# A change to a kernel

A Trainium2 kernel in raw Bass. Each change is traced through the code before it is run; then its result is given, and at the end why.

## The inputs

From the reference program:

~~~python
D_MODEL = 1024
BATCH = 1
SEQ = 256
DEPTH = 1
DEC_BATCH = 8
DEC_SEQ = 1
PAST_LEN = 1024
PAGE_SIZE = 128
HEAD_DIM = 64
A_HEADS = 8
A_WIDTH = A_HEADS * HEAD_DIM
A_DECAY_RANK = 64
A_ICLR_RANK = 64
A_GATE_RANK = 128
A_GN_EPS = 64e-5
B_HEADS = 8
B_KV_HEADS = 2
B_GROUP = B_HEADS // B_KV_HEADS
B_WIDTH = B_HEADS * HEAD_DIM
KV_WIDTH = B_KV_HEADS * HEAD_DIM
CMP_BLOCK = 32
CMP_HIDDEN = 128
SEL_BLOCK = 64
SEL_RATIO = SEL_BLOCK // CMP_BLOCK
TOP_N = 16
WINDOW = 512
Q_BLOCK = 128
FORCE_SCORE = 1e4
N_BUCKETS = 32
MAX_EXACT = N_BUCKETS // 2
MAX_DISTANCE = 1024
N_EXPERTS = 32
TOP_K = 4
D_FF = 1024
SWIGLU_ALPHA = 1.702
SWIGLU_LIMIT = 7.0
MOE_CHUNK = 128
NORM_EPS = 1e-6
NEG_INF = -1e30
A_COLS = (A_WIDTH, A_WIDTH, A_WIDTH, A_DECAY_RANK, A_ICLR_RANK, A_GATE_RANK)
A_PROJ = 3 * A_WIDTH + A_DECAY_RANK + A_ICLR_RANK + A_GATE_RANK
B_PROJ = B_WIDTH + 6 * KV_WIDTH + 3 * B_HEADS
GATE_PROJ = 2 * D_MODEL
MIX_COLS = (A_PROJ, B_PROJ, GATE_PROJ)
~~~

The reference program's inputs, by name, type and shape:

~~~text
x_prompt: float32 [1, 256, 1024]
x_sample: float32 [8, 1, 1024]
cache_cmp_kv: float32 [1, 80, 128, 2, 2, 64]
cache_sel_kv: float32 [1, 80, 128, 2, 2, 64]
state_win_kv: float32 [1, 8, 512, 2, 2, 64]
state_rwkv: float32 [1, 8, 8, 64, 64]
state_rwkv_shift: float32 [1, 8, 1792]
page_table: int32 [8, 8]
norm_attn: float32 [1, 1024]
w_in: float32 [1, 1024, 5144]
mu_shift: float32 [1, 1792]
w0: float32 [1, 512]
w_decay_up: float32 [1, 64, 512]
a0: float32 [1, 512]
w_iclr_up: float32 [1, 64, 512]
w_gate_up: float32 [1, 128, 512]
k_k: float32 [1, 512]
k_a: float32 [1, 512]
r_k: float32 [1, 8, 64]
ln_x_w: float32 [1, 512]
ln_x_b: float32 [1, 512]
pe_cmp_k: float32 [1, 32, 64]
pe_cmp_v: float32 [1, 32, 64]
w_cmp_k1: float32 [1, 2048, 128]
w_cmp_k2: float32 [1, 128, 64]
w_cmp_v1: float32 [1, 2048, 128]
w_cmp_v2: float32 [1, 128, 64]
rel_bias: float32 [32, 8]
w_br_a: float32 [1, 512, 1024]
w_br_b: float32 [1, 512, 1024]
w_out: float32 [1, 1024, 1024]
norm_ffn: float32 [1, 1024]
w_router: float32 [1, 1024, 32]
b_router: float32 [1, 32]
w_up: float32 [1, 32, 1024, 2048]
b_up: float32 [1, 32, 2048]
w_down: float32 [1, 32, 1024, 1024]
b_down: float32 [1, 32, 1024]
norm_final: float32 [1024]
~~~

## The kernel

This version passes the check below. Parts that the changes do not touch are left out, as marked.

~~~python
import math
from contextlib import ExitStack
import numpy as np
import concourse.bass as bass
from concourse import mybir
F32 = mybir.dt.float32
BF16 = mybir.dt.bfloat16
I32 = mybir.dt.int32
U32 = mybir.dt.uint32
ALU = mybir.AluOpType
ACT = mybir.ActivationFunctionType
AX = mybir.AxisListType.X
P = 128
# ... lines 14 to 23 left out
CH = 64
# ... lines 25 to 29 left out
NEXP, TOPK, FF = 32, 4, 1024
# ... lines 31 to 34 left out
MORE = 16
NCHUNK = NEXP + MORE
# ... lines 37 to 43 left out
def shape_constants():
# ... lines 45 to 51 left out
    masks = np.concatenate([np.eye(P), same / HD, same] + [np.tile(m, (2, 1)) for m in small], 1).astype(f)
# ... lines 53 to 56 left out
    bucket = np.where(dist < 16, dist, np.minimum(16 + (ratio * f(16)).astype(np.int32), 31))
# ... lines 58 to 74 left out
    tok = (P * np.arange(3)[None, :, None] + i[:, None, None]) + np.zeros((1, 1, TOPK), int)
    dest = np.stack([2 * tok + 1, 2 * (TOPK * tok + np.arange(TOPK)) + 1], -1).astype(f)
    pick = (np.arange(NEXP)[:, None] == np.arange(NEXP + 1)[None, :]).astype(f)
    return masks, carry, hot, cmp_seen, cols, samples, numbers, rank, dest, pick
def build(nc, a, o, scratch):
    ctx = ExitStack()
    with ctx:
# ... lines 82 to 91 left out
        def sb(stack, name, shape, dt=F32, side=None):
            return stack.enter_context(nc.sbuf_tensor(name, shape, dt, side=side))
        def at(name, shape, place, dt=F32):
            return nc.alloc_sbuf_tensor_at(name, shape, dt, offset=place)
# ... lines 96 to 106 left out
        psum = ctx.enter_context(nc.psum_tensor("bank", [P, 8, 512], F32))
        banks = [psum[:, i, :] for i in range(8)]
        masks = sb(ctx, "masks", [P, 3 * P + 11 * CH])
        ident, mean_m, ones_m = (masks[:, P * j:P * j + P] for j in range(3))
        id_m, low_m, up_m, upi_m, level0T_m, *level_m = (masks[:, 3 * P + CH * j:3 * P + CH * j + CH] for j in range(11))
        prm = sb(ctx, "prm", [P, NPRM])
        gain = sb(ctx, "ffn_gain", [P, D])
        R = {}
        after = P
        for name, cols_ in (("wr", KD * NEXP), ("num", 2 * P + 1), ("rk", 2 * P), ("br", NEXP), ("dest", 3 * TOPK * 2)):
            R[name] = masks[:, after:after + cols_]
            after += cols_
        R["wr"], R["rk"] = R["wr"].rearrange("p (c n) -> p c n", n=NEXP), R["rk"].rearrange("p (c n) -> p c n", n=P)
        R["dest"] = R["dest"].rearrange("p (t k j) -> p t k j", t=3, k=TOPK)
        R["in"] = sem("route_consts_in", True)
        R["gcol"] = sb(ctx, "gain_columns", [P, 4, 2])
        x = sb(ctx, "x", [P, 3, D])
        top_w = sb(ctx, "top_w", [P, 3, TOPK])
        src_row = sb(ctx, "src_row", [P, NCHUNK], U32)
        slot_tw = sb(ctx, "slot_tokens", [P, NCHUNK, 2])
# ... lines 127 to 129 left out
        PAIR = 4 * 4 * FF
        BASE = nc.sbuf_base
        LINE = 512
        DEAD = -(-(BASE + 4 * (NT - MT + 12) * T + 4 * 4 * HD) // LINE) * LINE
        SPARE = DEAD + 3 * PAIR
        SEL = SPARE + 21 * LINE
        TEMPS = SEL + 5 * PAIR
        pairs = [at(f"ring{i}", [P, 2, 2 * FF], z) for i, z in enumerate(
            [DEAD, DEAD + PAIR, DEAD + 2 * PAIR, SEL + 4 * PAIR] + [SEL + PAIR * i for i in range(4)])]
        ninth = at("ring_ninth", [P, 2, 2 * FF], TEMPS)
        ring_in = {2 * i: sem(f"ring_in{i}", True) for i in range(8)}
        def slot_of(k):
            return pairs[k // 2][:, k % 2, :]
        def upper_weights(sp, e, parts):
            for q in parts:
                sp.dma_start(pairs[q][:], a["w_up"][0][e, 256 * q:256 * q + 256, :].rearrange("(p c) n -> p c n", c=2)).then_inc(ring_in[2 * q], 16)
        def lower_weights(sp, e):
            for j in range(2):
                slot = 8 + 4 * e + 2 * j
                sp.dma_start(pairs[slot // 2][:], a["w_down"][0][e, 512 * j:512 * j + 512, :].rearrange("(p b c) n -> p b (c n)", b=2, c=2)).then_inc(ring_in[slot], 16)
        bias_rows, bias_picks = at("ex_bias", [2 * NEXP, 3 * FF], BASE + 16384), at("ex_pick", [2 * NEXP, NEXP + 1], BASE + 28672)
# ... lines 151 to 171 left out
        def cmp_piece(pool, p):
            src = a["cache_cmp_kv"][0].rearrange("n (q s r) a g d -> (n q s) (r a g d)", q=4, s=8)
            for t in range(2):
                pool.indirect_dma_start(C["raw"][p][:, t, :], None, src,
                                        bass.IndirectOffsetOnAxis(ap=C["idx"][:, p, t:t + 1], axis=0)).then_inc(C["raw_in"][p], 16)
        def cmp_weights(sp, dst, late, done, paced=False):
            for i, name in enumerate("kv"):
                for g, gs in enumerate(halves_of):
                    if paced and i + g:
# ... lines 181 to 189 stand in the diff
        def rwkv():
            C["w1"], C["w2"] = sb(front, "w_cmp1", [P, 2, 16, P]), sb(front, "w_cmp2", [P, 2, HD])
            C["idx"] = sb(front, "block_rows", [P, 8, 2], U32)
            C["gate_w"] = C["w1"][:].rearrange("p a b c -> p (a b c)").rearrange("p (r k n) -> p r k n", r=2, k=KD)
            C["gate_in"] = [sem(f"gate_w_in{i}", True) for i in range(2)]
            C["hT"] = sb(front, "hT", [P, KD, T])
            xf = x[:].rearrange("p a b -> p (a b)")
            late = gT[:].rearrange("p a b -> p (a b)")
            C["raw"] = [z.rearrange("p (t c) -> p t c", t=2) for z in (xf[:, 0:2048], late[:, 0:2048])]
# ... lines 199 to 202 left out
            C["sS"] = late[:, 2048:4096].rearrange("p (i j) -> p i j", j=HD)
# ... lines 204 to 218 left out
        def project(ps, ar, q, wc, av, br, vt, ktt, r, k, v):
            with nc.Block() as block, ExitStack() as st:
# ... lines 221 to 246 left out
                prmT, pv, hTp, hT_ok = sem("prm_turned"), sem("prev_turned"), sem("h_turned"), sem("h_ready")
# ... lines 248 to 261 left out
                def _(sp):
# ... lines 263 to 265 left out
                    sp.dma_start(masks[:], a["c_masks"]).then_inc(const_in, 16)
# ... lines 267 to 376 left out
                def _(dve):
# ... lines 378 to 401 left out
                    tt_(hT[:, :, TP:T], banks[7][:, NA_T * TS:(NA_T + KD) * TS].rearrange("p (k t) -> p k t", t=TS),
                        prm[:, PRM["norm_attn"]:PRM["norm_attn"] + KD].unsqueeze(2).to_broadcast([P, KD, TS]), ALU.mult).then_inc(hs_ok, 1)
# ... lines 404 to 459 left out
                    for p in range(8):
                        ts_(C["idx"][:, p, :], pages[:], 32.0, cols8[:, p:p + 1], ALU.mult, ALU.add).then_inc(C["idx_ok"], 1)
# ... lines 462 to 470 left out
                def _(pe):
# ... lines 472 to 475 left out
                    nc.tensor.transpose(banks[6][:, 0:NPRM], rows[:, :], ident[0:NPRM, 0:NPRM]).then_inc(prmT, 1)
# ... lines 477 to 566 left out
        def rwkv_chunks(ar, q, bk, wc, av, br, vt, ktt, r, v):
            with nc.Block() as block, ExitStack() as st:
# ... lines 569 to 706 left out
                def _(pe):
# ... lines 708 to 775 left out
                    def added(lo, lh, rh, start, ok):
# ... lines 777 to 1323 left out
        def attend_samples(sel, qg, yb, B1, sc_, sel_in, br_in):
            with nc.Block() as block, ExitStack() as st:
# ... lines 1326 to 1351 left out
                sexp, ptd, pte_a, pte_d, pv, y_ok, yt, ybt, ybe = (
                    sem("s_" + n) for n in ("exp", "p_turned", "pT_act", "pT_dve", "pv", "y_ready", "y_turned", "yb_turned", "yb_ready"))
# ... lines 1354 to 1396 left out
                def _(dve):
# ... lines 1398 to 1407 left out
                    for u in range(0, 20, 2):
# ... lines 1409 to 1416 left out
                        if u == 8:
# ... lines 1418 to 1420 left out
                            nc.vector.tensor_copy(sc4[:], sc[:][:, None, :].to_broadcast([P, 4, 32])).then_inc(cp_ok, 1)
# ... lines 1422 to 1468 left out
                def _(pe):
# ... lines 1470 to 1517 left out
                    for gi in range(6):
# ... lines 1519 to 1523 left out
                        if gi == 3:
                            pe.wait_ge(cp_ok, 1)
                            mmul(banks[3][:, 128:160], group, sc[:], start=True, stop=True)
                            nc.tensor.transpose(banks[3][:, 2 * P:3 * P], sc4[:].rearrange("p a b -> p (a b)"), ident).then_inc(impd, 1)
# ... lines 1528 to 1531 left out
                    for i in range(8):
                        mm = nc.tensor.transpose(banks[4 + i // 4][:, P * (i % 4):P * (i % 4) + P], ss[:, P * i:P * i + P], ident)
# ... lines 1534 to 1539 left out
                    for i in range(4):
                        mm = nc.tensor.transpose(banks[6][:, P * i:P * i + P], sw[:, P * i:P * i + P], ident)
# ... lines 1542 to 1556 left out
                    for g, gs in enumerate(halves_of):
                        mm = mmul(banks[3 + g][gs, 0:P], y[:], ident, start=True, stop=True)
                    mm.then_inc(yt, 1)
        def merge(sel, br_in):
            with nc.Block() as block, ExitStack() as st:
                mix = at("mixed", [P, KD, T], SPARE)
# ... lines 1563 to 1565 left out
                xT, part, fold, wr = M["xT"], M["part"], M["fold"], R["wr"]
# ... lines 1567 to 1571 left out
                root_w = at("table_of_root", [P, 1], TEMPS)
# ... lines 1573 to 1576 left out
                def _(sp):
# ... lines 1578 to 1583 left out
                    for dst, src in ((gain[:], bass.AP(a["norm_final"].tensor, 0, [[0, P], [1, D]])),
                                     (R["gcol"][:], a["norm_ffn"][0].rearrange("(q p c) -> p q c", q=4, c=2)),
                                     (R["br"], bass.AP(a["b_router"].tensor, 0, [[0, P], [1, NEXP]])),
                                     (R["wr"], a["w_router"][0].rearrange("(c p) n -> p c n", p=P)),
                                     (R["num"], a["c_numbers"]), (R["rk"], a["c_rank"]), (R["dest"], a["c_dest"])):
                        sp.dma_start(dst, src).then_inc(R["in"], 16)
# ... lines 1590 to 1598 left out
                def _(pool):
# ... lines 1600 to 1602 left out
                    pool.wait_ge(R["in"], 16 * 7)
# ... lines 1604 to 1606 left out
                def _(act):
                    nc.scalar.activation(root_w[:], ident[:, 0:1], ACT.Sqrt)
# ... lines 1609 to 1614 left out
                def _(dve):
                    step = stepper(dve, dve_chain)
                    tt_, stt = nc.vector.tensor_tensor, nc.vector.scalar_tensor_tensor
                    nc.vector.tensor_scalar(twice, ident, 2.0, None, ALU.mult).then_inc(twice_ok, 1)
                    nc.vector.memset(fold[:, NEXP:2 * NEXP], 1.0 / (NEXP * D))
                    for g in range(4):
                        gs = slice(NEXP * g, NEXP * g + NEXP)
                        nc.vector.tensor_copy(fold[gs, 0:NEXP], ident[gs, gs])
# ... lines 1623 to 1628 left out
                    dve.wait_ge(R["in"], 16 * 7)
                    tt_(wr[:], wr[:], prm[:, PRM["norm_ffn"]:PRM["norm_ffn"] + KD].unsqueeze(2).to_broadcast([P, KD, NEXP]), ALU.mult).then_inc(wr_ok, 1)
# ... lines 1631 to 1636 left out
                def _(pe):
# ... lines 1638 to 1668 left out
                    for m in range(KD):
                        gs = slice(NEXP * (m % 4), NEXP * (m % 4) + NEXP)
                        pe.wait_ge(sqd, m + 1)
                        mm = mmul(banks[3][gs, 0:T], R["rk"][:, 1, 0:NEXP], sqT[:, m, :], start=(m < 4), stop=(m >= 4))
                    mm.then_inc(partd, 1)
                    filled(banks[7], 1)
        B, S = {}, {}
        def expert_buffers():
            front.close()
            sb(moe, "ex_all", [P, (TEMPS - BASE) // 4])
            work = at("ex_work", [P, 8, 512], BASE)
            B["bias"], B["pick"] = bias_rows, bias_picks
            for name, shape, dt, place in (("pick_up", [2 * NEXP, SLOTS], F32, BASE + 28832), ("pick_down", [2 * NEXP, SLOTS], F32, BASE + 29088),
                                           ("si", [P, 1], U32, BASE + 29344), ("tw", [P, 2], F32, BASE + 29376),
                                           ("iota", [P, 3 * P], F32, SPARE), ("back", [P, 3 * P], F32, SPARE + 1536)):
                B[name] = at("ex_" + name, shape, place, dt)
            for i, name in enumerate(("h", "g", "lin", "sig", "y", "xg")):
                B[name] = work[:, i]
            for i, name in enumerate(("xT", "hT")):
                B[name] = work[:, 6 + i].rearrange("p (a b) -> p a b", a=4)
# ... lines 1689 to 1695 stand in the diff
            row_banks = [banks[i] for i in (0, 1, 2, 3, 7, 0)]
            xT, lparts, fold = M["xT"], M["part"], M["fold"]
            wr, br, num, rk, dest = (R[z] for z in ("wr", "br", "num", "rk", "dest"))
            ss, top_d = sb(st, "ffn_ss", [P, 3]), sb(st, "top_below", [P, 3, TOPK])
            lg = sb(st, "logits", [P, 3, NEXP])
            top, topi, topf = sb(st, "top8", [P, 3, 8]), sb(st, "top8_i", [P, 3, 8], U32), sb(st, "top8_f", [P, 3, 8])
# ... lines 1702 to 1705 left out
            tmp = sb(st, "route_tmp", [P, NEXP])
            part, slot, ocol, first = (sb(st, "rt_" + n, [P, 3, TOPK]) for n in ("part", "slot", "ocol", "first"))
            cell = at("cells", [P, 3, TOPK, 2, NEXP], SPARE + 3072)
            more_cell = at("more_cells", [P, 3, TOPK, 2, MORE], SPARE + 3072)
            ohr, xeq = at("one_hot_times", [P, 3, TOPK, NEXP], SPARE + 6144), at("extra_hit", [P, 3, TOPK, MORE], SPARE + 7680)
            own = at("first_rows", [P, 3, SLOTS], SPARE + 7680)
# ... lines 1712 to 1719 stand in the diff
            ss_ok, more_chain = Signal("ss_cleared"), Signal("rt_more_step")
            ms, root, h_ok, td, te, lgd, rkd = (sem("rt_" + n) for n in (
                "ms", "root", "h_ready", "turned", "x_ready", "logits", "ranks"))
            more_ok, more_tab, more_rows = (sem("rt_more_" + n) for n in ("cells", "table", "rows"))
            own_ok, first_d, first_ok = (sem("rt_first_" + n) for n in ("pick", "summed", "rows"))
            rst_ok, msd, asg_ok, mxr, ex, cell_ok, tab = (sem("rt_" + n) for n in (
                "rms_ready", "mean_squares", "assigned_ready", "below_ready", "exp", "cells_ready", "table"))
            def sp_routes(sp):
                sp.wait_ge(S["routes_done"], 1)
                sp.dma_start(ninth[:], a["w_up"][0][1, 0:256, :].rearrange("(p c) n -> p c n", c=2)).then_inc(S["ninth_in"], 16)
            def act_routes(act):
                act.wait_ge(ms, 2)
                nc.scalar.activation(ss[:], ss[:], ACT.Sqrt).then_inc(root, 1)
                nc.scalar.activation(warm[:], ident[:, 0:1], ACT.Exp)
                def rows_out(i):
# ... lines 1735 to 1740 left out
                    if i % 2:
                        t0 = TILES[t][0]
                        act.wait_ge(h_ok, i + 1)
                        act.dma_start(scratch["h"][t0:t0 + n, :], h[0:n, t, :]).then_inc(S["rows_stored"], 16)
# ... lines 1745 to 1752 left out
            def dve_routes(dve):
# ... lines 1754 to 1771 left out
                tt_(top_d[:], top[:, :, 0:TOPK], top[:, :, 0:1].to_broadcast([P, 3, TOPK]), ALU.subtract).then_inc(mxr, 1)
                step(nc.vector.tensor_copy(topf[:], topi[:]))
                step(tt_(oh[:], num[:, 0:NEXP].unsqueeze(1).unsqueeze(1).to_broadcast([P, 3, TOPK, NEXP]), topf[:, :, 0:TOPK].unsqueeze(3).to_broadcast([P, 3, TOPK, NEXP]), ALU.is_equal))
                red(asg[:], oh[:].rearrange("p t k e -> p t e k"), axis=AX).then_inc(asg_ok, 1)
                step(tt_(cell[:, :, :, 0, 0:NEXP], oh[:], dest[:, :, :, 0].unsqueeze(3).to_broadcast([P, 3, TOPK, NEXP]), ALU.mult))
# ... lines 1777 to 1779 left out
                step(tt_(top_w[:], top_w[:], tsum[:].unsqueeze(2).to_broadcast([P, 3, TOPK]), ALU.mult))
                step(tt_(cell[:, :, :, 1, 0:NEXP], oh[:], top_w[:].unsqueeze(3).to_broadcast([P, 3, TOPK, NEXP]), ALU.mult))
                dve.wait_ge(rkd, 1)
                step(nc.vector.tensor_copy(rank[:, 0:2, :].rearrange("p a b -> p (a b)"), banks[5][:, 0:64]))
                step(nc.vector.tensor_copy(rank[0:TS, 2, :], banks[5][0:TS, 64:96]))
                for t in range(3):
                    ts_(own[:, t, :], num[:, P:P + SLOTS], rank[:, t, 0:1], asg[:, t, 0:1], ALU.is_equal, ALU.mult).then_inc(own_ok, 1)
                step(tt_(ohr[:], oh[:], rank[:].unsqueeze(2).to_broadcast([P, 3, TOPK, NEXP]), ALU.mult))
# ... lines 1788 to 1795 stand in the diff
                step(nc.vector.tensor_copy(cnt[:], banks[5][:, 96:128]))
                step(ts_(extra[:], cnt[:], float(SLOTS), None, ALU.is_gt))
                for full in range(2, 5):
                    step(stt(extra[:], cnt[:], float(SLOTS * full), extra[:], ALU.is_gt, ALU.add))
# ... lines 1800 to 1807 stand in the diff
                step(nc.vector.tensor_copy(upto[:], base[0:1, :]))
                step(tt_(base[:], base[:], extra[:], ALU.subtract))
                for t in range(3):
                    step(ts_(B["iota"][:, P * t:P * t + P], num[:, 0:P], 2.0, float(2 * P * t + 1), ALU.mult, ALU.add))
                step(tt_(wl[:], upto[:].unsqueeze(1).to_broadcast([1, MORE, NEXP]),
                         num[0:1, 0:MORE].unsqueeze(2).to_broadcast([1, MORE, NEXP]), ALU.is_le))
                step(red(ov[:, MORE:2 * MORE], wl[:], axis=AX))
# ... lines 1815 to 1820 stand in the diff
                    ins = nc.vector.tensor_tensor(B["xT"][:, :, gs], bank.rearrange("p (k s) -> p k s", k=4)[:, :, gs],
                                                  R["gcol"][:, 2 * g:2 * g + 2].rearrange("p q c -> p (q c)").unsqueeze(2).to_broadcast([P, 4, SLOTS]), ALU.mult)
                ins.then_inc(S["xT_ready"], 1)
            def table_rows(step, bank, first_col, n, signal):
                b7 = bank[:, 0:2 * n].rearrange("p (a b) -> p a b", a=2)
                cols = slice(first_col, first_col + n)
                step(nc.vector.tensor_scalar(empty[:, cols], b7[:, 0, :], 0.0, 1e6, ALU.is_equal, ALU.mult))
                step(nc.vector.scalar_tensor_tensor(rows_f[:, cols], b7[:, 0, :], num[:, 2 * P:2 * P + 1], empty[:, cols], ALU.add, ALU.add))
                step(nc.vector.tensor_copy(slot_tw[:, cols, :].rearrange("p c j -> p j c"), b7))
                nc.vector.tensor_copy(src_row[:, cols], rows_f[:, cols]).then_inc(signal, 1)
            def dve_routes_more(dve):
# ... lines 1832 to 1834 left out
                step(tt_(ohr[:], oh[:], base[:].unsqueeze(1).unsqueeze(1).to_broadcast([P, 3, TOPK, NEXP]), ALU.mult))
                step(red(ocol[:], ohr[:], axis=AX))
                step(ts_(part[:], rki[:], float(SLOTS), None, ALU.is_ge))
                step(ts_(first[:], rki[:], float(SLOTS), None, ALU.is_lt))
                for full in range(2, 5):
                    step(stt(part[:], rki[:], float(SLOTS * full), part[:], ALU.is_ge, ALU.add))
                step(stt(slot[:], part[:], -float(SLOTS), rki[:], ALU.mult, ALU.add))
                step(stt(ocol[:], part[:], -1.0, ocol[:], ALU.add, ALU.add))
                step(stt(ocol[:], first[:], -100.0, ocol[:], ALU.mult, ALU.add))
                last = lambda ap, n: ap.unsqueeze(3).to_broadcast([P, 3, TOPK, n])
                step(tt_(xeq[:], num[:, 0:MORE].unsqueeze(1).unsqueeze(1).to_broadcast([P, 3, TOPK, MORE]), last(ocol[:], MORE), ALU.is_equal))
                for j in range(2):
                    step(tt_(more_cell[:, :, :, j, :], xeq[:], last(top_w[:] if j else dest[:, :, :, 0], MORE), ALU.mult))
                for t in range(3):
                    tt_(hit[:, t], num[:, P:2 * P].unsqueeze(1).to_broadcast([P, TOPK, P]), slot[:, t].unsqueeze(2).to_broadcast([P, TOPK, P]),
                        ALU.is_equal).then_inc(more_ok, 1)
                dve.wait_ge(more_tab, 1)
                table_rows(step, banks[7], NEXP, MORE, more_rows)
                dve.wait_ge(more_rows, 1)
            def pool_routes(pool):
                pool.wait_ge(S["rows_stored"], 48)
# ... lines 1856 to 1858 left out
            def pe_routes_more(pe):
                for i in range(12):
                    if i % TOPK == 0:
                        pe.wait_ge(more_ok, i // TOPK + 1)
                    n = TILES[i // TOPK][1]
                    mm = nc.tensor.matmul(banks[7][:, 0:2 * MORE], hit[0:n, i // TOPK, i % TOPK, :], more_cell[0:n, i // TOPK, i % TOPK].rearrange("p a b -> p (a b)"),
                                          start=(i == 0), stop=(i == 11))
                mm.then_inc(more_tab, 1)
            def pe_routes(pe):
                mmul = nc.tensor.matmul
                for lo, signal in ((1, msd), (0, lgd)):
                    for t, (t0, n) in enumerate(TILES):
                        mm = mmul(banks[4 + lo][0:n, NEXP * t:NEXP * t + NEXP], lparts[:, lo, t0:t0 + n],
                                  fold[:, NEXP * lo:NEXP * lo + NEXP], start=True, stop=True)
                    mm.then_inc(signal, 1)
                filled(banks[6], 2)
                for i in range(6):
                    t0, n = TILES[i // 2]
                    if i == 5:
                        pe.wait_ge(h_ok, 1)
                    for j in range(4):
                        mm = nc.tensor.transpose(row_banks[i][0:n, P * j:P * j + P], xT[:, 4 * (i % 2) + j, t0:t0 + n], ident)
                    mm.then_inc(td, 1)
                pe.wait_ge(asg_ok, 1)
                for t, (t0, n) in enumerate(TILES):
                    for u in range(t + 1):
                        nu = TILES[u][1]
                        mmul(banks[5][0:n, 32 * t:32 * t + 32], rk[0:nu, 0 if u == t else 1, 0:n], asg[0:nu, u, :], start=(u == 0), stop=(u == t))
# ... lines 1887 to 1893 stand in the diff
                    for g in range(2):
# ... lines 1895 to 1904 stand in the diff
                pe.wait_ge(first_ok, 1)
# ... lines 1906 to 1913 stand in the diff
                expert_tiles(B, S, st, *route(st))
            moe.close()
        def halves(table):
            return table.rearrange("t (c d) -> (t c) d", c=2)
        def expert_tiles(B, S, st, sp_routes, pool_routes, act_routes, dve_routes, pe_routes, gains, dve_routes_more, pool_routes_more, pe_routes_more):
            early_banks = ((2, 7), (2, 4), (0, 2), (0, 3), (1, 5), (1, 6))
            late_banks = ((2, 4), (2, 2), (0, 3), (0, 5), (1, 0), (1, 1))
# ... lines 1921 to 1923 left out
            names = ("w", "x_in", "x_turned", "xT", "up", "g", "lin", "sig", "l", "h", "h_turned", "hT", "down", "y_ready", "comb", "idx", "pick", "tw", "back", "added")
            w_in, x_in, x_turned, xT_ready, up_done, g_ready, lin_ready, sig_ready, l_ok, h_ready, h_turned, hT_ready, \
                down_done, y_ready, comb_ok, idx, pick_ok, tw_read, back_ok, added = (sem("more_" + n) for n in names)
# ... lines 1927 to 1930 left out
            sq, ms, root, y_ok = (sem("fin_" + n) for n in ("squares", "ms", "root", "y_ready"))
# ... lines 1932 to 1934 left out
            def each(eng, tile, count=None, routes_more=None):
                with eng.If((more_of(eng) if count is None else count) > 0):
                    if routes_more is not None:
# ... lines 1938 to 1941 left out
            with nc.Block() as block:
                @block.sync
                def _(sp):
                    sp_routes(sp)
                    def up(e, wait, parts=range(4), first_free=False):
                        for q in parts:
                            if first_free and q == 0:
                                sp.wait_ge(S["up_used"], 1)
                            elif wait and q < 3:
                                sp.wait_ge(S["up_used"], 3 * (e - 1) + q + 1)
                            elif wait:
                                sp.wait_ge(S["up_done"], e)
                            sp.dma_start(pairs[q][:],
                                         a["w_up"][0][bass.ds(e, 1), 256 * q:256 * q + 256, :].rearrange("e (p c) n -> (e p) c n", c=2)
                                         ).then_inc(ring_in[2 * q], 16)
                    def down(e, half, wait):
                        for j in range(2):
                            slot = 8 + 4 * half + 2 * j
                            if wait and j < 1:
                                sp.wait_ge(S["down_used"], 1 * (e - 2) + j + 1)
                            elif wait:
                                sp.wait_ge(S["down_done"], e - 1)
                            sp.dma_start(pairs[slot // 2][:],
                                         a["w_down"][0][bass.ds(e, 1), 512 * j:512 * j + 512, :].rearrange("e (p b c) n -> (e p) b (c n)", b=2, c=2)
                                         ).then_inc(ring_in[slot], 16)
                    up(1, True, (1, 2, 3))
                    up(2, True, first_free=True)
                    down(2, 0, True)
                    up(3, True)
                    down(3, 1, True)
                    with sp.Fori(2, NEXP // 2) as pair:
                        for half in range(2):
                            up(2 * pair + half, True)
                            down(2 * pair + half, half, True)
                    def further(c, e, first):
                        if not first:
                            sp.wait_ge(down_done, c)
# ... lines 1979 to 1982 left out
                    sp.wait_ge(S["down_done"], NEXP)
# ... lines 1984 to 1992 left out
                def _(pool):
                    step = stepper(pool, pool_chain)
                    last_row = pool.to_reg(2 * T - 1)
                    def gather(e, n, wait):
                        if wait:
                            pool.wait_ge(S["x_in"], 16 * (e - 1))
                        nc.gpsimd.tensor_copy(B["si"][:], src_row[:, bass.ds(e, 1)]).then_inc(S["idx"], 1)
                        pool.wait_ge(S["idx"], n)
                        if wait:
# ... lines 2002 to 2007 left out
                    pool.wait_ge(S["table_read"], 1)
# ... lines 2009 to 2011 left out
                    def further(c, e, first):
                        nc.gpsimd.tensor_copy(B["si"][:], src_row[:, bass.ds(c + NEXP, 1)]).then_inc(idx, 1)
                        pool.wait_ge(idx, c + 1)
# ... lines 2015 to 2023 left out
                def _(act):
                    act_routes(act)
                    def turned_h(e):
                        act.wait_ge(S["h_turned"], e + 1)
                        nc.scalar.activation(B["hT"][:].rearrange("p a b -> p (a b)"), banks[7][:], ACT.Copy).then_inc(S["hT_ready"], 1)
# ... lines 2029 to 2031 left out
                    def rows(e, wait):
                        act.wait_ge(S["down_done"], e + 1)
                        if wait:
                            act.wait_ge(S["comb"], 3 * e)
                        nc.scalar.activation(B["y"][:], banks[4][:], ACT.Copy).then_inc(S["y_ready"], 1)
# ... lines 2037 to 2053 left out
                    copy = lambda dst, bank: nc.scalar.activation(dst, bank[:], ACT.Copy)
                    def further(c, e, first):
                        act.wait_ge(g_ready, c + 1)
                        nc.scalar.activation(B["sig"][:], B["g"][:], ACT.Sigmoid, scale=1.702).then_inc(sig_ready, 1)
                        act.wait_ge(h_turned, c + 1)
                        copy(B["hT"][:].rearrange("p a b -> p (a b)"), banks[7]).then_inc(hT_ready, 1)
                        act.wait_ge(down_done, c + 1)
                        copy(y[:], banks[4]).then_inc(y_ready, 1)
                    each(act, further)
                    nc.scalar.activation(root_in[:], ident[:, 0:1], ACT.Sqrt)
# ... lines 2064 to 2077 left out
                def _(dve):
# ... lines 2079 to 2083 left out
                    def back(e):
                        nc.vector.tensor_copy(B["tw"][:], slot_tw[:, bass.ds(e, 1), :].rearrange("p c j -> p (c j)")).then_inc(S["tw_read"], 1)
                        dve.wait_ge(S["tw_read"], e + 1)
                        nc.vector.tensor_scalar(B["back"][:], B["iota"][:], B["tw"][:, 0:1], B["tw"][:, 1:2], ALU.is_equal, ALU.mult).then_inc(S["back_ready"], 1)
                    def adds(e, wait, to):
                        if wait:
                            dve.wait_ge(S["added"], 6 * e)
                        for i, (t, bank) in enumerate(to):
                            n = TILES[t][1]
                            dve.wait_ge(S["comb"], 3 * e + i // 2 + 1)
                            dst = x[0:n, t, 512 * (i % 2):512 * (i % 2) + 512]
                            nc.vector.tensor_tensor(dst, banks[bank][0:n, :], dst, ALU.add).then_inc(S["added"], 1)
                    def pick_upper(e):
                        nc.vector.tensor_copy(B["pick_up"][:], B["pick"][:, bass.ds(e, 1)].to_broadcast([2 * NEXP, SLOTS])).then_inc(S["pick_up"], 1)
                    def pick_lower(e):
                        dve.wait_ge(S["down_done"], e)
                        nc.vector.tensor_copy(B["pick_down"][:], B["pick"][:, bass.ds(e, 1)].to_broadcast([2 * NEXP, SLOTS])).then_inc(S["pick_down"], 1)
                    def tile(e):
                        dve.wait_ge(S["up_done"], e + 1)
                        nc.vector.tensor_scalar(g[:], banks[0][:], 7.0, None, ALU.min).then_inc(S["g_ready"], 1)
                        nc.vector.tensor_scalar(lin[:], banks[1][:], 7.0, -7.0, ALU.min, ALU.max).then_inc(S["u_read"], 1)
                        dve.wait_ge(S["g_ready"], e + 1)
                        dve.wait_ge(S["u_read"], e + 1)
# ... lines 2107 to 2111 left out
                    back(0)
                    dve.wait_ge(S["rows_stored"], 48)
# ... lines 2114 to 2119 left out
                    back(1)
# ... lines 2121 to 2123 left out
                    with dve.Fori(3, LATE) as e:
                        adds(e - 2, True, early_banks)
                        back(e - 1)
# ... lines 2127 to 2130 left out
                    back(LATE - 1)
                    with dve.Fori(LATE, NEXP - 1) as e:
# ... lines 2133 to 2136 left out
                        back(e)
# ... lines 2138 to 2140 left out
                    back(NEXP - 1)
                    more_tiles = more_of(dve)
                    adds(NEXP - 1, True, late_banks)
                    dve.wait_ge(S["added"], 6 * NEXP)
                    def further(c, e, first):
                        if not first:
                            dve.wait_ge(down_done, c)
                        nc.vector.tensor_copy(B["pick_up"][:], B["pick"][:, bass.ds(e, 1)].to_broadcast([2 * NEXP, SLOTS])).then_inc(pick_ok, 1)
                        dve.wait_ge(x_turned, c + 1)
                        for k in range(2):
                            ks = slice(SLOTS * k, SLOTS * k + SLOTS)
                            mul = nc.vector.tensor_tensor(B["xT"][:, :, ks], banks[6].rearrange("p (k s) -> p k s", k=4)[:, :, ks],
                                                          prm[:, PRM["norm_ffn"] + 4 * k:PRM["norm_ffn"] + 4 * k + 4].unsqueeze(2).to_broadcast([P, 4, SLOTS]), ALU.mult)
# ... lines 2154 to 2163 left out
                        nc.vector.tensor_copy(B["tw"][:], slot_tw[:, bass.ds(c + NEXP, 1), :].rearrange("p c j -> p (c j)")).then_inc(tw_read, 1)
                        dve.wait_ge(tw_read, c + 1)
                        nc.vector.tensor_scalar(B["back"][:], B["iota"][:], B["tw"][:, 0:1], B["tw"][:, 1:2], ALU.is_equal, ALU.mult).then_inc(back_ok, 1)
                        dve.wait_ge(comb_ok, c + 1)
                        for i, (t, bank) in enumerate(sums):
                            n = TILES[t][1]
                            dst = x[0:n, t, 512 * (i % 2):512 * (i % 2) + 512]
                            nc.vector.tensor_tensor(dst, banks[bank][0:n, :], dst, ALU.add).then_inc(added, 1)
                        dve.wait_ge(added, 6 * (c + 1))
# ... lines 2173 to 2195 left out
                def _(pe):
                    mmul = nc.tensor.matmul
                    def turn_x(e, back=False):
                        pe.wait_ge(S["x_in"], 16 * e)
                        if back:
                            pe.wait_ge(S["added"], 6 * (e - 2))
                        for k in range(4):
                            mm = nc.tensor.transpose(banks[6][:, P * k:P * k + P], B["xg"][:, 256 * (k // 2):256 * (k // 2) + 256].rearrange("s (p c) -> s c p", c=2)[:, k % 2, :], ident)
                        mm.then_inc(S["x_turned"], 1)
                    def turn_h(e):
                        pe.wait_ge(S["h_ready"], e + 1)
                        for k in range(4):
                            mm = nc.tensor.transpose(banks[7][:, P * k:P * k + P], B["h"][:].rearrange("s (p c) -> s c p", c=4)[:, k, :], ident)
                        mm.then_inc(S["h_turned"], 1)
                    def comb(e, wait, to, read=None):
                        pe.wait_ge(S["y_ready"], e + 1)
                        pe.wait_ge(S["back_ready"], e + 1)
                        if wait:
                            pe.wait_ge(S["added"], 6 * e)
                        for i, (t, bank) in enumerate(to):
                            if bank == 0:
                                pe.wait_ge(S["u_read"], read)
                            hs = slice(SLOTS * (i % 2), SLOTS * (i % 2) + SLOTS)
# ... lines 2219 to 2225 stand in the diff
                            pe.wait_ge(S["u_read"], e)
                        pe.wait_ge(S["pick_up"], e + 1)
                        for n in (0, 2, 1, 3):
                            lo, es = SLOTS * (n % 2), slice(NEXP * (n // 2), NEXP * (n // 2) + NEXP)
                            mmul(banks[n // 2][lo:lo + SLOTS, :], B["pick_up"][es, :], B["bias"][es, 512 * n:512 * n + 512], start=True, stop=False)
                        pe.wait_ge(S["xT_ready"], e + 1)
                        for k in range(KD):
                            if back and k == 2:
                                comb(e - 2, back > 1, early_banks)
                            if back and k == 4:
                                pe.wait_ge(S["added"], 6 * (e - 2) + 1)
                            if wait and not late and k == 4:
                                turn_h(e - 1)
                            if first_pair is not None and k == 0:
                                pe.wait_ge(first_pair, 16)
                            elif k == 0:
                                pe.wait_ge(ring_in[k], 16 * e)
                            elif k % 2 == 0:
                                pe.wait_ge(ring_in[k], 16 * (e + 1))
                            for n in range(4):
                                lo = SLOTS * (n % 2)
                                mm = mmul(banks[n // 2][lo:lo + SLOTS, :], B["xT"][:, k % 4, SLOTS * (k // 4):SLOTS * (k // 4) + SLOTS],
# ... lines 2248 to 2253 stand in the diff
                        if wait:
                            pe.wait_ge(S["y_ready"], e)
                        if late:
                            pe.wait_ge(S["added"], 6 * (e - 1) + 1)
                        pe.wait_ge(S["pick_down"], e + 1)
                        for n in range(2):
                            mmul(banks[4][SLOTS * n:SLOTS * n + SLOTS, :], B["pick_down"][0:NEXP, :], B["bias"][0:NEXP, 2 * FF + 512 * n:2 * FF + 512 * n + 512],
                                 start=True, stop=False)
                        for j in range(2):
                            pe.wait_ge(ring_in[8 + 4 * half + 2 * j], 16 * (pair + 1))
                            for c in range(4):
                                k = 4 * j + c
                                for n in range(2):
                                    mm = mmul(banks[4][SLOTS * n:SLOTS * n + SLOTS, :], B["hT"][:, k % 4, SLOTS * (k // 4):SLOTS * (k // 4) + SLOTS],
                                              slot_of(8 + 4 * half + 2 * j + c // 2)[:, D * (c % 2) + 512 * n:D * (c % 2) + 512 * n + 512], start=False, stop=(k == KD - 1))
# ... lines 2269 to 2276 stand in the diff
                    down(0, 0, 0, False)
                    up(2, True, 1)
                    turn_x(3, True)
                    down(1, 0, 1, True)
                    up(3, True, 2)
                    turn_x(4, True)
                    down(2, 1, 0, True)
                    with pe.Fori(2, LATE // 2) as pair:
                        up(2 * pair, True, 2)
                        turn_x(2 * pair + 1, True)
                        down(2 * pair - 1, pair - 1, 1, True)
                        up(2 * pair + 1, True, 2)
                        turn_x(2 * pair + 2, True)
                        down(2 * pair, pair, 0, True)
                    comb(LATE - 2, True, late_banks, LATE)
                    turn_h(LATE - 1)
                    down(LATE - 1, LATE // 2 - 1, 1, True, True)
                    def expert(e, pair, half, more):
                        up(e, True, 0, True)
                        comb(e - 1, True, late_banks, e + 1)
# ... lines 2297 to 2305 left out
                    comb(NEXP - 1, True, late_banks, NEXP)
                    def further(c, e, first):
                        if not first:
                            pe.wait_ge(added, 6 * c)
                        pe.wait_ge(x_in, 16 * (c + 1))
                        for k in range(4):
                            mm = nc.tensor.transpose(banks[6][:, P * k:P * k + P], B["xg"][:, P * k:P * k + P], ident)
# ... lines 2313 to 2316 left out
                        for n in range(4):
# ... lines 2318 to 2321 left out
                            mm = mmul(banks[n // 2][lo:lo + SLOTS, :], B["pick_up"][0:NEXP, :], B["bias"][0:NEXP, 512 * n:512 * n + 512], start=False, stop=True)
                        mm.then_inc(up_done, 1)
                        pe.wait_ge(h_ready, c + 1)
                        for k in range(4):
                            mm = nc.tensor.transpose(banks[7][:, P * k:P * k + P], B["h"][:, P * k:P * k + P], ident)
                        mm.then_inc(h_turned, 1)
                        pe.wait_ge(hT_ready, c + 1)
                        for n in range(2):
# ... lines 2330 to 2333 left out
                            mm = mmul(banks[4][lo:lo + SLOTS, :], B["pick_up"][0:NEXP, :], B["bias"][0:NEXP, 2 * FF + 512 * n:2 * FF + 512 * n + 512], start=False, stop=True)
                        mm.then_inc(down_done, 1)
                        pe.wait_ge(y_ready, c + 1)
                        pe.wait_ge(back_ok, c + 1)
                        for i, (t, bank) in enumerate(sums):
                            hs = slice(SLOTS * (i % 2), SLOTS * (i % 2) + SLOTS)
                            mm = mmul(banks[bank], B["back"][hs, P * t:P * t + P], y[hs, :], start=True, stop=True)
                        mm.then_inc(comb_ok, 1)
                    pe.wait_ge(S["added"], 6 * NEXP)
# ... lines 2343 to 2377 left out
~~~

## The check

Each version is built for the chip and then run in the instruction-level simulator with its race detector on. The run must end, and the outputs must be finite and agree with the reference within bounds. A version can fail by a data race, a semaphore race, a deadlock, NaN or inf, wrong values, a read of memory that it has not written, or a refusal by the build. The simulator fills memory that was never written with NaN and refuses most reads of bytes that still belong to an earlier tile.

## Change 1, to the kernel above

~~~diff
--- before.py
+++ after.py
@@ -181,9 +181,9 @@
                         sp.wait_ge(done, 16 * (2 * i + g))
                     sp.dma_start(dst[gs, i], a[f"w_cmp_{name}1"][0][1024 * late:1024 * late + 1024, :].rearrange("(r d) n -> d r n", d=HD)).then_inc(done, 16)
         halves_of = (slice(0, HD), slice(HD, P))
-        def filled(bank, n):
+        def filled(bank, n, dense=masks[:, 0:2 * P]):
             for _ in range(n):
-                nc.tensor.matmul(bank[:, 0:2 * P], ident, masks[:, 0:2 * P], start=True, stop=True)
+                nc.tensor.matmul(bank[:, 0:2 * P], ident, dense, start=True, stop=True)
         def gate_weights(sp, g):
             c0 = 3096 + 256 * g
             sp.dma_start(C["gate_w"][:, g % 2], a["w_in"][0][:, c0:c0 + 256].rearrange("(k p) n -> p k n", p=P)).then_inc(C["gate_in"][g % 2], 16)
@@ -1689,7 +1689,7 @@
             B["x0"] = work[:, 7]
             B["rows"] = work[:, 0:6].rearrange("p (a b) c -> p a (b c)", a=3)
             for n in ("up_used", "down_used", "x_in", "x_turned", "xT_ready", "up_done", "g_ready", "sig_ready", "h_ready",
-                      "h_turned", "hT_ready", "down_done", "y_ready", "tw_read", "back_ready", "comb", "added", "u_read", "idx", "pick_up", "pick_down", "rows_stored", "table_read", "routes_done", "ninth_in"):
+                      "h_turned", "hT_ready", "down_done", "y_ready", "tw_read", "back_ready", "comb", "added", "u_read", "idx", "pick_up", "pick_down", "rows_stored", "table_read", "routes_done", "ninth_in", "table"):
                 S[n] = sem("ex_" + n)
         def route(st):
             h = B["rows"]
@@ -1712,8 +1712,10 @@
             oh = at("one_hot", [P, 3, TOPK, NEXP], SPARE + 8448)
             rki, base = at("rt_rank_k", [P, 3, TOPK], SPARE + 9984), at("extra_base", [P, NEXP], SPARE + 10048)
             hit = xT[:].rearrange("p a b -> p (a b)")[:, 0:3 * TOPK * P].rearrange("p (a b c) -> p a b c", a=3, b=TOPK)
-            rows_f = sb(st, "rows_f", [P, NCHUNK])
-            empty = sb(st, "rows_empty", [P, NCHUNK])
+            late_hits = {1: ((0, 2, masks[:, P:P + 2 * P].rearrange("p (k c) -> p k c", c=P)), (2, 4, R["rk"])),
+                         2: ((0, 3, at("hit_of_samples", [P, 3, P], SPARE + 6144)[:]), (3, 4, at("hit_of_samples_last", [P, 1, P], SPARE + 10176)[:]))}
+            hits = {0: ((0, 4, hit[:, 0]),), **late_hits}
+            rows_f, empty = (masks[:, after + NCHUNK * i:after + NCHUNK * i + NCHUNK] for i in range(2))
             ov = sb(st, "over_f", [1, 2 * MORE])
             wl, upto = sb(st, "over_w", [1, MORE, NEXP]), sb(st, "over_upto", [1, NEXP])
             warm = sb(st, "table_of_exp", [P, 1])
@@ -1788,8 +1790,9 @@
                 step(red(rki[:], ohr[:], axis=AX))
                 dve.wait_ge(td, 6)
                 for t in range(3):
-                    tt_(hit[:, t], num[:, P:2 * P].unsqueeze(1).to_broadcast([P, TOPK, P]), rki[:, t].unsqueeze(2).to_broadcast([P, TOPK, P]),
-                        ALU.is_equal).then_inc(cell_ok, 1)
+                    for k0, k1, where in hits[t]:
+                        tt_(where, num[:, P:2 * P].unsqueeze(1).to_broadcast([P, k1 - k0, P]), rki[:, t, k0:k1].unsqueeze(2).to_broadcast([P, k1 - k0, P]),
+                            ALU.is_equal).then_inc(cell_ok, 1)
                 dve.wait_ge(bias_in, 96)
                 nc.vector.tensor_copy(B["pick_up"][:], B["pick"][:, 0:1].to_broadcast([2 * NEXP, SLOTS])).then_inc(S["pick_up"], 1)
                 nc.vector.tensor_copy(B["pick_down"][:], B["pick"][:, 0:1].to_broadcast([2 * NEXP, SLOTS])).then_inc(S["pick_down"], 1)
@@ -1800,8 +1803,6 @@
                 step(nc.vector.memset(tmp[:], 1.0))
                 dve.wait_ge(S["x_turned"], 1)
                 gains(banks[4])
-                dve.wait_ge(tab, 1)
-                table_rows(step, banks[7], 0, NEXP, S["table_read"])
                 step(nc.vector.tensor_tensor_scan(base[:], tmp[:], extra[:], 0.0, ALU.mult, ALU.add))
                 step(nc.vector.memset(ov[:], 0.0))
                 step(nc.vector.tensor_copy(ov[:, 0:1], base[0:1, NEXP - 1:NEXP]))
@@ -1815,6 +1816,8 @@
                 step(ts_(ov[:, MORE:2 * MORE], ov[:, MORE:2 * MORE], float(NEXP - 1), None, ALU.min))
                 nc.vector.tensor_copy(over[:], ov[:]).then_inc(S["routes_done"], 1)
                 dve.wait_ge(S["routes_done"], 1)
+                dve.wait_ge(S["table"], 1)
+                table_rows(step, banks[7], 0, NEXP, S["table_read"])
             def gains(bank):
                 for g in range(2):
                     gs = slice(SLOTS * g, SLOTS * g + SLOTS)
@@ -1887,7 +1890,7 @@
                 for u, (_, nu) in enumerate(TILES):
                     mm = mmul(banks[5][:, 96:128], rk[0:nu, 1, :], asg[0:nu, u, :], start=(u == 0), stop=(u == 2))
                 mm.then_inc(rkd, 1)
-                filled(banks[6], 2)
+                filled(banks[6], 2, num[:, 0:2 * P])
                 for t, (_, n) in enumerate(TILES):
                     pe.wait_ge(own_ok, t + 1)
                     pe.wait_ge(h_ok, 2 * t + 2)
@@ -1895,10 +1898,11 @@
                         mm = mmul(banks[4][SLOTS * g:SLOTS * g + SLOTS, :], own[0:n, t, :], h[0:n, t, 512 * g:512 * g + 512], start=(t == 0), stop=(t == 2))
                 mm.then_inc(first_d, 1)
                 def table(t):
-                    pe.wait_ge(cell_ok, t + 1)
+                    pe.wait_ge(cell_ok, 2 * t + 1)
                     n = TILES[t][1]
                     for k in range(TOPK):
-                        mm = mmul(banks[7][:, 0:2 * NEXP], hit[0:n, t, k, :], cell[0:n, t, k].rearrange("p a b -> p (a b)"),
+                        k0, _, where = [z for z in hits[t] if z[0] <= k < z[1]][0]
+                        mm = mmul(banks[7][:, 0:2 * NEXP], where[0:n, k - k0, :], cell[0:n, t, k].rearrange("p a b -> p (a b)"),
                                   start=(t == 0 and k == 0), stop=(t == 2 and k == 3))
                     return mm
                 table(0)
@@ -1906,8 +1910,7 @@
                 for k in range(4):
                     mm = nc.tensor.transpose(banks[4][:, P * k:P * k + P], B["x0"][:, 256 * (k // 2):256 * (k // 2) + 256].rearrange("s (p c) -> s c p", c=2)[:, k % 2, :], ident)
                 mm.then_inc(S["x_turned"], 1)
-                table(1)
-                table(2).then_inc(tab, 1)
+                return table
             return sp_routes, pool_routes, act_routes, dve_routes, pe_routes, gains, dve_routes_more, pool_routes_more, pe_routes_more
         def experts():
             with ExitStack() as st:
@@ -2219,7 +2222,7 @@
                             mm = mmul(banks[bank], B["back"][hs, P * t:P * t + P], B["y"][hs, :], start=True, stop=True)
                             if i % 2:
                                 mm.then_inc(S["comb"], 1)
-                    def up(e, wait, back, late=False, first_pair=None, e_ninth=False):
+                    def up(e, wait, back, late=False, first_pair=None, e_ninth=False, table=None):
                         if late:
                             pe.wait_ge(S["added"], 6 * (e - 1))
                         elif wait:
@@ -2248,6 +2251,9 @@
                                           (ninth[:, k, :] if e_ninth and k < 2 else slot_of(k))[:, 512 * n:512 * n + 512], start=False, stop=(k == KD - 1))
                             if k % 2 and k < KD - 1:
                                 mm.then_inc(S["up_used"], 1)
+                            if table is not None and k == 1:
+                                table(1)
+                                table(2).then_inc(S["table"], 1)
                         mm.then_inc(S["up_done"], 1)
                     def down(e, pair, half, wait, late=False):
                         pe.wait_ge(S["hT_ready"], e + 1)
@@ -2269,8 +2275,8 @@
                             if j < 1:
                                 mm.then_inc(S["down_used"], 1)
                         mm.then_inc(S["down_done"], 1)
-                    pe_routes(pe)
-                    up(0, False, 0, False, ring_in[0])
+                    table = pe_routes(pe)
+                    up(0, False, 0, False, ring_in[0], False, table)
                     turn_x(1)
                     up(1, True, 0, False, S["ninth_in"], True)
                     turn_x(2)
~~~

### Trace

1. The hunks, in order.
   - `filled` gains `dense`, defaulting to `masks[:, 0:2 * P]`.
   - Semaphore `S["table"]` is added.
   - Hits for t=1 move to `masks` columns 128:384 and `R["rk"]`. Hits for t=2 move to SPARE+6144 and SPARE+10176. `rows_f` and `empty` move into `masks` from column `after`.
   - Hits are written in pieces, each incrementing `cell_ok`.
   - `table_rows` on bank 7 moves behind `routes_done` and now waits `S["table"]` instead of `tab`.
   - The second `filled` in `pe_routes` reads `num`.
   - `table(t)` waits `cell_ok` at 2t+1 and picks its piece.
   - `table(1)` and `table(2)` leave `pe_routes` and run inside `up(0)` after k=1, with the last incrementing `S["table"]`.

2. Columns of `masks`. The tile has 384+704 = 1088. From 128: `wr` 256 gives 128:384, `num` 257 gives 384:641, `rk` 256 gives 641:897, `br` 32 gives 897:929, `dest` 24 gives 929:953. So `after` is 953. NCHUNK is 48, so `rows_f` is 953:1001 and `empty` 1001:1049, inside 1088. `num`, `dest` and `ident` are untouched. The old contents (`level_m` and others) belong to earlier blocks.

3. Does anyone still read `wr` (128:384) when hit 1 is written? `wr` feeds the logits in `merge`. The default `filled` also reads columns 0:256. In `pe_routes` the first `filled(banks[6], 2)` precedes the transposes that increment `td`, and DVE passes `dve.wait_ge(td, 6)` before any hit. The Trainium skill's TensorE page says MATMULs complete in program order, so `td` covers that filler. The second filler comes after `rkd` and could overlap the hit writes. It now reads `num[:, 0:2 * P]`, columns 384:640, loaded by DMA and never rewritten in the printed lines. Closed.

4. Is `rk` free? `pe_routes` reads it for `banks[5]`, and the last of those matmuls carries `mm.then_inc(rkd, 1)`. DVE waited `rkd` before copying ranks, ahead of the hits. `dve_routes_more` does not read `rk` or `wr`. Closed by `dve.wait_ge(rkd, 1)`.

5. SPARE bytes. `iota` 0:1536, `back` 1536:3072, `cell` 3*4*2*32*4 = 3072 bytes gives 3072:6144, `ohr` 6144:7680, `own` 7680:8448, `oh` 8448:9984, `rki` 9984:10032, `base` 10048:10176. The sample hit [P,3,P] is 1536 bytes, 6144:7680, exactly `ohr`. The last one is 512 bytes, 10176:10688, below SEL at 21*512 = 10752. The last reader of `ohr` is `step(red(rki[:], ohr[:], axis=AX))`, which is stepped before the hit. The next write of `ohr` is in `dve_routes_more`, after DVE's `S["table"]` wait. `own`, which PE may still be reading, is not touched. The later scan into `base` ends at 10176, where the new tile begins. Closed.

6. Shapes. t=0 has one piece of 4, `hit[:, 0]`. t=1 has pieces 0:2 and 2:4, each [P,2,128]. t=2 has 0:3 and 3:4. Each input is broadcast to [P, k1-k0, P], matching. In `table`, k=3 at t=2 selects (3,4) and index 0. k=2 at t=1 selects `R["rk"]` index 0. The stationary slices are [n,128] with unit step, n being the tile's rows, and start at partition 0, as do the `cell` rows. All are fp32 in SBUF, legal for both engines.

7. `cell_ok` reaches 1 after t=0, 3 after t=1, 5 after t=2. The waits are 1, 3, 5. Each covers all pieces up to its tile, and only DVE increments it, in order. `cell` itself was written by stepped instructions before the hits.

8. Does moving the table create a cycle? PE: `table(0)`, four transposes, `x_turned`, then `up(0)`. That needs `pick_up` ≥ 1 (DVE increments it before the moved block), `xT_ready` ≥ 1 (from `gains(banks[4])`, also before) and `ring_in[0]` ≥ 16. The printed `sync` body of this block begins by waiting `routes_done` and then fills the ninth pair and expert 1, so expert 0's pair was issued earlier. After k=1 PE needs `cell_ok` 3 and 5, present already, and then raises `S["table"]`. DVE then continues. The arguments of `up(0, False, 0, False, ring_in[0], False, table)` land on e, wait, back, late, first_pair, e_ninth, table. At k=1 `up_used` becomes 1 as before. The hidden condition in front of the printed `u_read` wait asks for e = 0 there, which is met anyway. No cycle.

9. What may now overlap the `ninth` DMA? It writes 16 KiB at TEMPS. `ex_all` fills BASE to TEMPS, so the `st` tensors may begin at TEMPS and lie beneath it. The DMA waits only `routes_done`, which no longer follows `tab`. PE may still run tables 1 and 2, reading `cell` and the moved hits, none at TEMPS. Hit 0 stays in `xT`, whose address is left out. Is its read finished? `table(0)` precedes the transposes signalling `x_turned`, and DVE waits `x_turned` before `gains` and hence before `routes_done`. DVE after `routes_done` touches bank 7, `num`, `rows_f`, `empty`, `slot_tw` and `src_row`: the first two buffers are in `masks`, the last two are allocated on `ctx`. PE's `own`, `asg` and `h` reads also precede `x_turned`. Closed by `dve.wait_ge(S["x_turned"], 1)`.

10. Bank 7. `table(0)` starts the group with start at k=0. Between it and `table(1)` PE writes bank 4, then banks 0 and 1 in `up(0)`. The PSUM page says `first_mm` clears only its own bank, so bank 7 keeps its partial sums. The `row_banks[4]` use of bank 7 was evacuated before `table(0)`, which follows `pe.wait_ge(h_ok, 2 * t + 2)` up to 6. The next writer is `turn_h(0)` inside `up(1)` at k=4, behind `h_ready` ≥ 1, raised by `tile(0)` on DVE, after `table_rows` has stepped its bank reads. DVE reads bank 7 while PE works on banks 0 and 1, so there is no collision.

11. Consumers of the table. Pool waits `table_read` 1, still raised once by the final copy into `src_row`. `back(0)` reads `slot_tw` on DVE after a stepped write. `iota` is stepped before. In `table_rows`, `empty` is written, stepped, then read, and `rows_f` likewise before the copy. `dve_routes_more` writes `part`, `slot`, `ocol` and `first` afresh before reading, and takes `base`, `oh` and `rki` from SPARE, which the ninth load does not reach. It refills all of `hit` in `xT`, and `pe_routes_more` reads that same `hit`.

12. Resources. One more semaphore is taken, and the count in use is left out. `tab` simply goes unused. SBUF stack use shrinks by 384 bytes per partition. No name clash shows.

13. No fault is found. The riskiest new access is the ninth-pair DMA running beside the postponed tables. It is closed by the moved buffers and, for hit 0, by the `x_turned` wait before `routes_done`. What remains uncertain is an unseen reader of the reused `masks` columns or of SPARE+10176. The forecast is a pass.

Verdict before the run: it passes the check (chance of passing: 86 in 100).

### Result

The version passed the check.

## Why change 1 passed

A near version failed with a data race:

~~~text
RaceCondition: Single-core race (core 0)
WRITE(rows_empty) without proper synchronization with prior op WRITE(ring_ninth_57) that updates ex_ninth_in to 16, but this WRITE only waited on ex_ninth_in >= 0 since its last clear or decrement (140 increments before that are not counted). The prior op is SDMA packets on HWDGE queue of SP (qSPDynamicHW) engines 0,1,2,3,4,5,6,7,8,9,10,11,12,13,14,15 (#127 on engine 0).
[cut]
~~~

From that version to this one:

~~~diff
--- before.py
+++ after.py
@@ -1716,6 +1716,5 @@
                          2: ((0, 3, at("hit_of_samples", [P, 3, P], SPARE + 6144)[:]), (3, 4, at("hit_of_samples_last", [P, 1, P], SPARE + 10176)[:]))}
             hits = {0: ((0, 4, hit[:, 0]),), **late_hits}
-            rows_f = sb(st, "rows_f", [P, NCHUNK])
-            empty = sb(st, "rows_empty", [P, NCHUNK])
+            rows_f, empty = (masks[:, after + NCHUNK * i:after + NCHUNK * i + NCHUNK] for i in range(2))
             ov = sb(st, "over_f", [1, 2 * MORE])
             wl, upto = sb(st, "over_w", [1, MORE, NEXP]), sb(st, "over_upto", [1, NEXP])
~~~

The weak place is `table_rows`, which now runs after `nc.vector.tensor_copy(over[:], ov[:]).then_inc(S["routes_done"], 1)`. That increment releases `sp.wait_ge(S["routes_done"], 1)` and the DMA into `ninth[:]` at TEMPS. So every byte that DVE writes in `table_rows` must lie outside that 16 KiB tile.

The line that keeps this right is `rows_f, empty = (masks[:, after + NCHUNK * i:after + NCHUNK * i + NCHUNK] for i in range(2))`. It puts both buffers in columns 953 to 1048 of `masks`, which has 1088. `slot_tw` and `src_row` are allocated on `ctx`.

The near version differs only there, with both buffers on the `st` stack: `rows_f = sb(st, "rows_f", [P, NCHUNK])` and `empty = sb(st, "rows_empty", [P, NCHUNK])`. Its message names WRITE(rows_empty) against WRITE(ring_ninth_57), with the write having waited only on `ex_ninth_in >= 0`. The stack tensor therefore overlapped the ninth pair, and DVE had no wait on that DMA. The message names the pair and the missing wait. That the postponement behind `routes_done` exposed them follows from the code: before this change `table_rows` ran ahead of that increment, which ordered it before the DMA.

The rule is that a DMA and an engine write to the same bytes must be ordered, for instance by a semaphore between them. It comes from the message; the Trainium skill's overview also calls unsynced concurrent access a real hazard.

The trace in hindsight. Step 9 decided it: it noted that `st` tensors may lie beneath the ninth DMA and that "the first two buffers are in `masks`"; step 2 supplies the columns, recounted as 953:1001 and 1001:1049.

Step 8 has one false detail: it calls the condition in front of the `u_read` wait hidden and says that the wait asks for e = 0. The diff prints that condition, `elif wait:`, and `up(0, False, ...)` skips the wait altogether; the conclusion stands.

Step 10 rests in part on a left-out line: "`h_ready` ≥ 1, raised by `tile(0)` on DVE, after `table_rows` has stepped its bank reads". The last read of `b7`, the `slot_tw` copy, is stepped, as the step says; the line that raises `h_ready` is not printed.

Steps 5 and 9 rested on left-out lines: other readers of SPARE and the address of `xT`. Step 12 left the semaphore count open. The pass settles for the simulator, on the paths that this run executed, the doubt about unseen readers of the reused `masks` columns and SPARE+10176, and the semaphore count for the build. It does not settle the chip, which was not run.

To carry over. When work is moved past the semaphore increment that releases a DMA, check that each buffer the moved work reads or writes, small stack temporaries included, lies outside that DMA's destination or is ordered with it.
